# A change to a kernel

A Trainium2 kernel in Tile for eight cores. Each change is traced through the code before it is run; then its result is given, and at the end why.

## The inputs

From the reference program:

~~~python
D_MODEL = 1024
BATCH = 1
SEQ = 512
DEPTH = 2
N_EVEN = (DEPTH + 1) // 2
N_ODD = DEPTH // 2
EPS = 1e-6
S5_WIDTH = D_MODEL // 2
S5_GROUP = 16
S5_GROUPS = S5_WIDTH // S5_GROUP
S5_STATE = 64
DT_MIN = 1e-3
DT_MAX = 1e-1
SWA_HEADS = 8
SWA_HEAD_DIM = 64
SWA_WIDTH = SWA_HEADS * SWA_HEAD_DIM
DILATED_CONFIGS = ((128, 1), (512, 4), (2048, 16))
SWA_BLOCK = 128
ROPE_THETA = 10000.0
EVEN_IN = S5_WIDTH + 3 * SWA_WIDTH
EVEN_MIX = S5_WIDTH + SWA_WIDTH
MLSTM_HEADS = 8
MLSTM_HEAD_DIM = D_MODEL // MLSTM_HEADS
MLSTM_WIDTH = MLSTM_HEADS * MLSTM_HEAD_DIM
MLSTM_CHUNK = 64
CONV_WIDTH = 4
ODD_IN = 4 * MLSTM_WIDTH + 2 * MLSTM_HEADS
MLP_HIDDEN = 4 * D_MODEL
kernel_name = 'hybrid_s5_dilated_swa_mlstm_trunk'
~~~

The reference program's inputs, by name, type and shape, before any split over the cores:

~~~text
x: bfloat16 [1, 512, 1024]
norm_mix_g: bfloat16 [2, 1024]
norm_mlp_g: bfloat16 [2, 1024]
mlp_w1: bfloat16 [2, 1024, 4096]
mlp_w2: bfloat16 [2, 4096, 1024]
ev_w_in: bfloat16 [1, 1024, 2048]
s5_a_re: bfloat16 [1, 32, 64]
s5_a_im: bfloat16 [1, 32, 64]
s5_log_dt: bfloat16 [1, 32]
s5_b_re: bfloat16 [1, 32, 64, 16]
s5_b_im: bfloat16 [1, 32, 64, 16]
s5_c_re: bfloat16 [1, 32, 16, 64]
s5_c_im: bfloat16 [1, 32, 16, 64]
s5_d: bfloat16 [1, 512]
s5_w_glu: bfloat16 [1, 512, 512]
swa_q_g: bfloat16 [1, 64]
swa_k_g: bfloat16 [1, 64]
ev_w_out: bfloat16 [1, 1024, 1024]
od_w_in: bfloat16 [1, 1024, 4112]
od_b_gates: bfloat16 [1, 16]
od_conv_w: bfloat16 [1, 4, 2048]
od_conv_b: bfloat16 [1, 2048]
od_head_g: bfloat16 [1, 1024]
od_w_out: bfloat16 [1, 1024, 1024]
~~~

## The kernel

This version passes the check below. Parts that the changes do not touch are left out, as marked.

~~~python
import math
import numpy as np
import ml_dtypes
import concourse.bass as bass
from concourse import mybir
ALL = ("core_a", "core_b", "hbm")
AF = mybir.ActivationFunctionType
OP = mybir.AluOpType
F32 = mybir.dt.float32
BF = mybir.dt.bfloat16
AX = mybir.AxisListType
# ... lines 12 to 17 stand in the diff
        "mlp_w2": (None, ALL, None),
        "s5_a_re": (None, ALL, None),
        "s5_a_im": (None, ALL, None),
        "s5_log_dt": (None, ALL),
        "s5_b_re": (None, ALL, None, None),
# ... lines 23 to 25 left out
        "s5_d": (None, ALL),
        "s5_w_glu": (None, None, ALL),
        "od_head_g": (None, ALL),
    }
def _tables():
    ident = np.eye(128)
    p = np.arange(128)[:, None]
    j = np.arange(512)[None, :]
    mult = lambda d: ((d >= 0) & (d <= 128)) * 1.0 + ((d >= 0) & (d % 4 == 0)) * 1.0 + ((d >= 0) & (d % 16 == 0)) * 1.0
# ... lines 35 to 43 left out
    blk = (np.arange(128)[:, None] // 64 == np.arange(128)[None, :] // 64) / 64.0
    inv = 10000.0 ** (-np.arange(0, 64, 2) / 64.0)
    ang = inv[np.arange(128) % 32][:, None] * np.arange(512)[None, :]
    tb = np.concatenate([ident, rot, blk], axis=1).astype(ml_dtypes.bfloat16)
    tm = np.concatenate([mb, ctr], axis=1).astype(ml_dtypes.bfloat16)
    um = np.where(f < p, 1e30, 0.0)
    idx = np.concatenate([np.arange(9), 8.0 * np.arange(1, 65)])[None, :] * np.ones((128, 1))
# ... lines 51 to 53 left out
def kernel(tc, ins, outs):
    nc = tc.nc
    out = outs[0]
    V, S, G, T, SY = nc.vector, nc.scalar, nc.gpsimd, nc.tensor, nc.sync
    tbl_b, tbl_m, tbl_i, tbl_f = _tables()
    tb_d = nc.inline_tensor(tbl_b, name="ktb")
# ... lines 60 to 62 left out
    pid = nc.sync.partition_id()
    with tc.sbuf_pool(name="sb", bufs=1) as sb, tc.psum_pool(name="pp", bufs=1) as pp:
        cnt = [0]
        PERS = ("ye", "xn", "xs", "r", "ln", "sq", "xf", "tt", "rl", "h")
        cur = [sb]
        def open_pool(name):
# ... lines 69 to 75 stand in the diff
                return sb.tile(shape, dt, name=f"{nm}{cnt[0]}", tag=nm, bufs=SHARED[nm])
            pool = sb if nm in PERS else cur[0]
            return pool.tile(shape, dt, name=f"{nm}{cnt[0]}")
# ... lines 79 to 128 stand in the diff
        um, idx = idt[:, 0:128], idt[:, 128:201]
        DEP = mybir.DependencyInfo(mybir.DependencyClass.Sync, mybir.DependencyReason.DATA)
        chain = []
        def load(o, i, after=None, depth=3):
            d = SY.dma_start(out=o, in_=i)
            if after is not None:
                tc.add_manual_dep(d.ins, after.ins.name, DEP, reason="phase gate")
            if len(chain) >= depth:
# ... lines 137 to 146 stand in the diff
                load(w1[:, h * 2:(h + 1) * 2], ins["mlp_w1"][l, h * 256:(h + 1) * 256, :].rearrange("(k p) f -> p k f", p=128), after)
            return w1
        def load_w2(l, after):
            w2 = st([128, 4, 1024], BF, "w2_")
# ... lines 151 to 157 stand in the diff
        onesm = sb.tile([128, 128], BF, name="onesm")
        V.memset(onesm[:], 1.0 / 128.0)
        epsb = sb.tile([128, 1], F32, name="epsb")
        V.memset(epsb[:], EPS)
        lneps = sb.tile([128, 1], F32, name="lneps")
        V.memset(lneps[:], math.log(EPS))
        on32 = sb.tile([128, 128], F32, name="on32")
        G.memset(on32[:], 1.0)
        def coll(o, i, **kw):
            with tc.collective(replica_groups=GROUPS, shared_outs=[o], sems=1) as cc:
                (recv,) = cc.sems
                inc = cc.remote_dma_broadcast_einops(o, i, remote_sem=recv, **kw)
                cc.wait_inc(recv, inc, acquire=[o])
        def fold_gain(E, w, gi, a=0, b=8):
            shape = [128, b - a] + list(w.shape[2:])
            g = gbf[:, gi, a:b]
# ... lines 174 to 179 stand in the diff
            p = ps((128, 64))
            for k in range(8):
                T.matmul(p[:], ones[:], sq[:, k, :], start=(k == 0), stop=(k == 7))
            ln = st([128, 64], F32, "ln")
            S.activation(out=ln[:], in_=p[:], func=AF.Ln, scale=1.0 / 1024, bias=epsb[:])
            r = st([128, 64], F32, "r")
            S.activation(out=r[:], in_=ln[:], func=AF.Exp, scale=power)
# ... lines 187 to 209 stand in the diff
            return p.rearrange("p (r f) -> p r f", r=8)
        xbd = st([128, 2, 2, 8, 64], BF, "xbd")
        clb = st([128, 2, 2, 9, 64], BF, "clb")
        G.memset(xbd[:], 0.0)
# ... lines 214 to 259 stand in the diff
        V.tensor_scalar(out=ph[:, 1], in0=ph[:, 0], scalar1=0.25, scalar2=None, op0=OP.add)
        rd = st([128, 2, 2, 73], F32, "rd")
        MAGIC = 12582912.0
# ... lines 263 to 290 stand in the diff
        V.tensor_mul(kr[:], kr[:], k2[:])
        k3, k4 = st([128, 2], F32, "k3"), st([128, 2], F32, "k4")
        V.tensor_mul(k3[:], li, a32[:, 0, :])
        V.tensor_mul(k4[:], lr1[:], a32[:, 1, :])
        V.tensor_sub(ki[:], k3[:], k4[:])
        V.tensor_mul(ki[:], ki[:], k2[:])
        def cmul(E, orr, oi, a_r, a_i, b_r, b_i, shape, neg_im=False):
            t = [st(shape, F32, "cm") for _ in range(4)]
            E.tensor_mul(t[0][:], a_r, b_r)
            E.tensor_mul(t[1][:], a_i, b_i)
            E.tensor_sub(orr, t[0][:], t[1][:])
            E.tensor_mul(t[2][:], a_r, b_i)
            E.tensor_mul(t[3][:], a_i, b_r)
            if neg_im:
                E.tensor_add(t[2][:], t[2][:], t[3][:])
                E.tensor_scalar(out=oi, in0=t[2][:], scalar1=-1.0, scalar2=0.0, op0=OP.mult, op1=OP.add)
            else:
                E.tensor_add(oi, t[2][:], t[3][:])
        bb = st([128, 2, 2, 16], F32, "bb")
        bc2 = lambda a: a.unsqueeze(2).broadcast_to([128, 2, 16])
        b32 = st([128, 2, 2, 16], F32, "b32")
        V.tensor_copy(out=b32[:], in_=braw[:])
        cmul(V, bb[:, 0], bb[:, 1], bc2(kr[:]), bc2(ki[:]), b32[:, 0], b32[:, 1], [128, 2, 16])
# ... lines 314 to 337 stand in the diff
            n = 0
            for i in range(2):
                for j in range(2):
                    n += 1
                    T.matmul(o, xbd[:, i, j, lag, :], clb[:, i, j, 0, :], start=(n == 1), stop=(n == 4 and lag > 0))
            if lag == 0:
# ... lines 344 to 387 stand in the diff
        T.matmul(pm[:], blk64, qsq[:], start=True, stop=True)
        pr = ps()
        T.matmul(pr[:], rotg[:], qk[:], start=True, stop=True)
        lnq = cur[0].tile([128, 512], F32, name="lnq", tag="f2", bufs=2)
        S.activation(out=lnq[:], in_=pm[:], func=AF.Ln, bias=epsb[:])
        rsq = lnq
        S.activation(out=rsq[:], in_=lnq[:], func=AF.Exp, scale=-0.5)
        t1 = st([128, 512], F32, "t1")
        V.tensor_mul(t1[:], qk[:], cosg)
        t2 = cur[0].tile([128, 512], F32, name="t2", tag="f2", bufs=2)
        V.tensor_mul(t2[:], pr[:], sinr)
        V.tensor_add(t1[:], t1[:], t2[:])
        qT = st([64, 512], F32, "qT")
        kT = st([64, 512], F32, "kT")
        V.tensor_mul(qT[:], t1[0:64, :], rsq[0:64, :])
        V.tensor_mul(kT[:], t1[64:128, :], rsq[64:128, :])
        pv = ps((128, 4, 128), BF)
# ... lines 405 to 410 stand in the diff
            for j in range(2):
                for l in range(8):
                    T.matmul(pvs[:, i, j, :], wst[:, i, j, l, :], u3[0:64, :, l], start=(l == 0), stop=(l == 7))
        rc = rotc.unsqueeze(1).broadcast_to([128, 2, 2, 64])
        rsn = rots.unsqueeze(1).broadcast_to([128, 2, 2, 64])
        ma, mb_, vm, zz = (st([128, 2, 2, 64], F32, "s5t") for _ in range(4))
# ... lines 417 to 421 left out
        V.tensor_tensor_scan(out=fl(zz[:]), data0=fl(rho[:]), data1=fl(vm[:]), initial=0.0, op0=OP.mult, op1=OP.add)
# ... lines 423 to 428 left out
        py = ps()
# ... lines 430 to 433 left out
        for l in range(8):
            for i in range(2):
                for j in range(2):
                    n += 1
                    T.matmul(py3[:, 1:64, l], clb[:, i, j, l + 1, :], ss[:, i, j, 0:63], start=False, stop=(n == 32), skip_group_check=True)
        ya = st([64, 512], BF, "ya")
        ge = cur[0].tile([64, 512], F32, name="ge", tag="f2", bufs=2)
        S.activation(out=ge[:], in_=py[0:64, :], func=AF.Square)
        V.tensor_scalar(out=ge[:], in0=ge[:], scalar1=0.044715, scalar2=1.0, op0=OP.mult, op1=OP.add)
        V.tensor_mul(ge[:], ge[:], py[0:64, :])
        V.tensor_scalar(out=ge[:], in0=ge[:], scalar1=-27.0, scalar2=None, op0=OP.max)
        S.activation(out=ge[:], in_=ge[:], func=AF.Exp, scale=-2.0 * math.sqrt(2.0 / math.pi))
        S.activation(out=ge[:], in_=ge[:], func=AF.Ln, bias=1.0)
# ... lines 447 to 453 stand in the diff
            kn = (q + 1) * 128
            psc = ps()
            T.matmul(psc[:, 0:kn], qT[:, q * 128:kn], kT[:, 0:kn], start=True, stop=False)
            T.matmul(psc[:, 0:kn], ident, maskb[:, 384 - 128 * q:512], start=False, stop=True)
            V.tensor_reduce(out=negm[:, q:q + 1], in_=psc[:, 0:kn], axis=AX.X, op=OP.max, negate=True)
            pe = st([128, 4, 128], BF, "pe")
            S.activation(out=pe[:, 0:q + 1, :].rearrange("p a b -> p (a b)"), in_=psc[:, 0:kn], func=AF.Exp, bias=negm[:, q:q + 1])
            ppt = ps((128, 4, 128), BF)
            for k in range(q + 1):
                T.transpose(ppt[:, k, :], pe[:, k, :], ident)
            pT = st([128, 4, 128], BF, "pT")
            V.tensor_mul(pT[:, 0:q + 1, :], ppt[:, 0:q + 1, :], ctr[:, 3 - q:4, :])
            for k in range(q + 1):
                T.matmul(po[:, q * 128:kn], va[:, k, :], pT[:, k, :], start=(k == 0), stop=(k == q))
        ye = st([128, 512], BF, "ye")
        rcd = cur[0].tile([128, 512], F32, name="rcd", tag="f2", bufs=2)
        S.activation(out=rcd[0:64, :], in_=po[0:64, :], func=AF.Ln)
        S.activation(out=rcd[64:128, :], in_=rcd[0:64, :], func=AF.Exp, scale=-1.0)
        V.tensor_mul(ye[64:128, :], po[64:128, :], rcd[64:128, :])
        pz = ps()
# ... lines 474 to 491 stand in the diff
                    d = h * 4 + b
# ... lines 493 to 501 stand in the diff
                    mm = T.matmul(v8(pz[m][:]), w1[:, k, m * 128:(m + 1) * 128], rhs(xa, k), start=(k == 0), stop=False)
                    if k + m == 0 and hook:
                        hook(mm)
            hs = []
            for m in range(4):
                for k in range(4, 8):
                    T.matmul(v8(pz[m][:]), w1[:, k, m * 128:(m + 1) * 128], rhs(xa, k), start=False, stop=(k == 7))
                rl = st([128, 512], F32, "rl")
                S.activation(out=rl[:], in_=pz[m][:], func=AF.Relu)
                h = st([128, 512], BF, "h")
                V.tensor_mul(h[:], pz[m][:], rl[:])
                hs.append(h)
            xn = st([128, 8, 64], F32, "xn")
            xs = [st([128, 4, 64], BF, "xs") for _ in range(2)]
            snds, rcvs = [], []
            for hf in range(2):
                snd = st([128, 8, 4, 64], BF, "snd")
                rcvs.append(st([128, 8, 4, 64], BF, "rcv"))
                for b in range(4):
                    d = hf * 4 + b
                    p = ps()
                    for m in range(4):
                        T.matmul(p[:], w2[:, m, d * 128:(d + 1) * 128], hs[m][:], start=(m == 0), stop=(m == 3))
                    if b % 2 == 0:
                        S.activation(out=snd[:, :, b, :], in_=v8(p[:]), func=AF.Copy)
# ... lines 527 to 551 stand in the diff
        wg = st([128, 8, 2], BF, "wg")
        bg = st([128, 1], BF, "bg")
        def load_odd(mm):
            osrc = ins["od_w_in"][0, :, :].rearrange("(k p) c -> p k c", p=128)
            with nc.allow_non_contiguous_dma(reason="gate columns"):
                for i in range(2):
                    load(wg[:, :, i:i + 1], osrc[:, :, bass.ds(pid + 4096 + 8 * i, 1)], mm)
                    load(bg[i * 64:(i + 1) * 64, 0:1], ins["od_b_gates"][0:1, bass.ds(pid + 8 * i, 1)].broadcast_to([64, 1]))
# ... lines 560 to 566 stand in the diff
        for h in range(4):
            fold_gain(V, owin[:, :, h], 2)
# ... lines 569 to 579 stand in the diff
        def inproj(m, a, b):
            for k in range(a, b):
                mm = T.matmul(v8(pj[m][:]), ws[m][:, k, :], rhs(xa2, k), start=(k == 0), stop=(k == 7))
            return mm
# ... lines 584 to 591 left out
        wout_o = st([128, 8, 1024], BF, "wout")
        load_wout(wout_o, ins["od_w_out"][0, :, :], 1, mo)
        w1_1 = load_w1(1, mo)
        w2_1 = load_w2(1, mo)
# ... lines 596 to 598 left out
        S.activation(out=fa[:], in_=gt[64:128, :], func=AF.Abs, bias=bg32[64:128, :])
        S.activation(out=fa[:], in_=fa[:], func=AF.Exp, scale=-1.0)
        S.activation(out=fa[:], in_=fa[:], func=AF.Ln, bias=1.0)
        fm = st([64, 512], F32, "fm")
        V.tensor_scalar(out=fm[:], in0=gt[64:128, :], scalar1=bg32[64:128, :], scalar2=0.0, op0=OP.add, op1=OP.min)
        Fc = st([64, 512], F32, "Fc")
        V.tensor_tensor_scan(out=Fc[:], data0=fm[:], data1=fa[:], initial=0.0, op0=OP.add, op1=OP.subtract)
        ig = st([64, 512], F32, "ig")
        V.scalar_tensor_tensor(out=ig[:], in0=gt[0:64, :], scalar=bg32[0:64, :], in1=Fc[:], op0=OP.add, op1=OP.subtract)
# ... lines 608 to 611 left out
        V.tensor_scalar(out=acol[:], in0=pac[:], scalar1=-0.5 * math.log(128.0), scalar2=None, op0=OP.add)
        Mx = st([128, 512], F32, "Mx")
        V.tensor_tensor_scan(out=Mx[0:64], data0=ig[:], data1=ig[:], initial=0.0, op0=OP.max, op1=OP.max)
        V.tensor_copy(out=Mx[64:128], in_=Mx[0:64])
        Md = st([128, 4, 128], F32, "Md")
        G.tensor_tensor(out=Md[:], in0=Mx[:].rearrange("p (a b) -> p a b", a=4), in1=um.unsqueeze(1).broadcast_to([128, 4, 128]), op=OP.add)
        fmx = st([64, 512], F32, "fmx")
        G.tensor_tensor(out=fmx[:], in0=Fc[:], in1=Mx[0:64], op=OP.add)
        G.tensor_scalar(out=fmx[:], in0=fmx[:], scalar1=-27.0, scalar2=None, op0=OP.max)
        def decays():
# ... lines 622 to 624 left out
            for s in range(4):
                S.activation(out=Dt[s][:, 0:128], in_=Md[:, s, :], func=AF.Exp, scale=-1.0, bias=acol[:, s:s + 1])
            em = st([128, 512], F32, "em")
            for h in range(2):
                S.activation(out=em[h * 64:(h + 1) * 64], in_=fmx[:], func=AF.Exp, scale=-2.0, bias=lneps[0:64, :])
            return Dt, em
        qkT = []
        for i in range(2):
            qp = st([128, 515], BF, "qp")
            V.memset(qp[:, 0:3], 0.0)
            V.tensor_mul(qp[:, 3:515], pj[1 + i][:], rb2)
            p = ps()
# ... lines 637 to 643 stand in the diff
        pv2 = ps((128, 4, 128), BF)
        for t in range(4):
# ... lines 646 to 652 stand in the diff
        G.tensor_scalar(out=og[:], in0=og[:], scalar1=-43.0, scalar2=None, op0=OP.max)
        S.activation(out=og[:], in_=og[:], func=AF.Exp, scale=-1.0)
        S.activation(out=og[:], in_=og[:], func=AF.Ln, bias=1.0)
        pn, pd = ps(), ps()
        pts = []
        for s in range(4):
            w = 512 - 128 * s
            p = ps()
            T.matmul(p[:, 0:w], qkT[1][:, s * 128:(s + 1) * 128], qkT[0][:, s * 128:512], start=True, stop=True)
# ... lines 662 to 667 left out
        for s in range(4):
            w = 512 - 128 * s
            T.matmul(pd[:, s * 128:512], ones[:], pts[s][:, 0:w], start=(s == 0), stop=(s == 3), skip_group_check=True)
        ddn = st([128, 512], F32, "ddn")
        nsq = st([128, 512], BF, "nsq")
        S.activation(out=nsq[:], in_=pn[:], func=AF.Square)
        pms = ps()
        T.matmul(pms[:], onesm[:], nsq[:], start=True, stop=True)
        S.activation(out=ddn[:], in_=pd[:], func=AF.Square, scale=1e-3)
        V.tensor_max(ddn[:], ddn[:], em[:])
        tot = st([128, 512], F32, "tot")
        V.tensor_add(tot[:], pms[:], ddn[:])
        S.activation(out=tot[:], in_=tot[:], func=AF.Ln)
# ... lines 681 to 709 stand in the diff
~~~

## The check

Each version is built for the chip and then run in the instruction-level simulator with its race detector on. The run must end, and the outputs must be finite and agree with the reference within bounds. A version can fail by a data race, a semaphore race, a deadlock, NaN or inf, wrong values, a read of memory that it has not written, or a refusal by the build. The simulator fills memory that was never written with NaN and refuses most reads of bytes that still belong to an earlier tile. Tile gives a tile its slot at its first write; tiles of one tag take their slots in the order in which the code first writes them, while other ready work may be reordered; a deadlock over slots is found when the kernel is built.

## Change 1, to the kernel above

~~~diff
--- before.py
+++ after.py
@@ -12,6 +12,7 @@
 GROUPS = [list(range(8))]
 EPS = 1e-6
 TWO_PI = 6.283185
+SIN_SET = "silu_and_others"
 def input_shard_spec():
     return {
         "mlp_w1": (None, None, ALL),
@@ -69,7 +70,7 @@
             guard = tc.sbuf_pool(name=name, bufs=1, reuse_waits="tile")
             cur[0] = guard.__enter__()
             return guard
-        SHARED = {"xf": 2, "rcv": 2, "xa": 4, "snd": 2, "rcv": 2, "wout": 2, "rl": 2, "h": 4, "tt": 2, "sq": 1, "ln": 1, "r": 4, "xn": 2, "xs": 4, "cm": 4, "w1_": 1, "w2_": 1}
+        SHARED = {"xf": 2, "yr": 1, "rcv": 2, "xa": 4, "snd": 2, "rcv": 2, "wout": 2, "rl": 2, "h": 4, "tt": 2, "sq": 1, "ln": 1, "r": 4, "xn": 2, "xs": 4, "cm": 4, "w1_": 1, "w2_": 1}
         def st(shape, dt=F32, nm="t"):
             cnt[0] += 1
             if nm in SHARED:
@@ -79,50 +80,48 @@
         def ps(shape=(128, 512), dt=F32, tag="ps", bufs=8):
             cnt[0] += 1
             return pp.tile(list(shape), dt, name=f"ps{cnt[0]}", tag=tag, bufs=bufs)
-        nc.scalar.preload_act_table_set("natural_log_exp_and_others")
         tb = sb.tile([128, tbl_b.shape[1]], BF, name="tb")
-        S.dma_start(out=tb[:], in_=tb_d[:, :])
+        SY.dma_start(out=tb[:], in_=tb_d[:, :])
         ev = open_pool("ev")
         xt = st([128, 4, 1024], BF, "xt")
-        for t in range(4):
-            SY.dma_start(out=xt[:, t, :], in_=ins["x"][0, t * 128:(t + 1) * 128, :])
-        prm = st([49, 128], BF, "prm")
+        for t in range(2):
+            SY.dma_start(out=xt[:, 2 * t:2 * t + 2, :], in_=ins["x"][0, t * 256:(t + 1) * 256, :].rearrange("(t p) d -> p t d", p=128))
+        prm = st([23, 128], BF, "prm")
+        prm2 = st([27, 128], BF, "prm2")
         flat = lambda n: ins[n][:, :, :].flatten()
         rows = lambda a: a.rearrange("(r p) -> r p", p=128)
         S.dma_start(out=prm[0:2, :], in_=rows(flat("s5_a_re")))
         S.dma_start(out=prm[2:4, :], in_=rows(flat("s5_a_im")))
-        S.dma_start(out=prm[4:5, 0:64], in_=ins["swa_q_g"][0:1, :])
-        S.dma_start(out=prm[4:5, 64:128], in_=ins["swa_k_g"][0:1, :])
-        S.dma_start(out=prm[8:24, :], in_=rows(ins["norm_mix_g"][:, :].flatten()))
-        S.dma_start(out=prm[24:40, :], in_=rows(ins["norm_mlp_g"][:, :].flatten()))
-        S.dma_start(out=prm[5:6, :], in_=ins["od_head_g"][0:1, :])
-        S.dma_start(out=prm[6:7, 0:64], in_=ins["s5_d"][0:1, :])
-        S.dma_start(out=prm[6:7, 64:128], in_=ins["s5_d"][0:1, :])
-        for i in range(2):
-            SY.dma_start(out=prm[40 + 4 * i:44 + 4 * i, :], in_=ins["od_conv_w"][0, :, bass.ds(pid * 128 + 1024 * i, 128)])
-            SY.dma_start(out=prm[(7, 48)[i]:(7, 48)[i] + 1, :], in_=ins["od_conv_b"][0:1, bass.ds(pid * 128 + 1024 * i, 128)])
         ldt = st([128, 2], BF, "ldt")
         for g in range(2):
             src = ins["s5_log_dt"][0, :].rearrange("(j g) -> g j", g=2)[g:g + 1, :]
-            S.dma_start(out=ldt[g * 64:(g + 1) * 64, :], in_=src.broadcast_to([64, 2]))
+            G.dma_start(out=ldt[g * 64:(g + 1) * 64, :], in_=src.broadcast_to([64, 2]))
         idt = sb.tile([128, tbl_i.shape[1]], F32, name="idt")
         S.dma_start(out=idt[:], in_=ti_d[:, :])
+        S.dma_start(out=prm[4:20, :], in_=rows(ins["norm_mix_g"][:, :].flatten()))
+        S.dma_start(out=prm[20:21, 0:64], in_=ins["swa_q_g"][0:1, :])
+        S.dma_start(out=prm[20:21, 64:128], in_=ins["swa_k_g"][0:1, :])
         braw = st([128, 2, 2, 16], BF, "braw")
-        craw = st([64, 2, 128], BF, "craw")
+        craw = st([64, 2, 2, 64], BF, "craw")
         for i, n in enumerate(("re", "im")):
             S.dma_start(out=braw[:, i], in_=ins["s5_b_" + n][:, :, :, :].flatten().rearrange("(j p c) -> p j c", p=128, c=16))
-            for h in range(2):
-                S.dma_start(out=craw[:, i, h * 64:(h + 1) * 64], in_=ins["s5_c_" + n][0, :, :, :].rearrange("g c s -> (g c) s"))
+            G.dma_start(out=craw[:, i, 0, :], in_=ins["s5_c_" + n][0, :, :, :].rearrange("g c s -> (g c) s"))
+        G.dma_start(out=prm[21:22, 0:64], in_=ins["s5_d"][0:1, :])
         win = st([128, 8, 256], BF, "win")
         wsrc = ins["ev_w_in"][0, :, :].rearrange("(k p) c -> p k c", p=128)
         for i, b0 in ((2, 0), (3, 1536), (0, 512), (1, 1024)):
             SY.dma_start(out=win[:, :, i * 64:(i + 1) * 64], in_=wsrc[:, :, bass.ds(pid * 64 + b0, 64)])
-        xo = st([64, 1024], BF, "xo")
-        SY.dma_start(out=xo[:], in_=ins["x"][0, bass.ds(pid * 64, 64), :])
         tf = st([128, tbl_f.shape[1]], F32, "tf")
         SY.dma_start(out=tf[:], in_=tf_d[:, :])
         tm = st([128, tbl_m.shape[1]], BF, "tm")
         SY.dma_start(out=tm[:], in_=tm_d[:, :])
+        xo = st([64, 1024], BF, "xo")
+        SY.dma_start(out=xo[:], in_=ins["x"][0, bass.ds(pid * 64, 64), :])
+        SY.dma_start(out=prm2[0:16, :], in_=rows(ins["norm_mlp_g"][:, :].flatten()))
+        SY.dma_start(out=prm2[16:17, :], in_=ins["od_head_g"][0:1, :])
+        for i in range(2):
+            SY.dma_start(out=prm2[17 + 5 * i:21 + 5 * i, :], in_=ins["od_conv_w"][0, :, bass.ds(pid * 128 + 1024 * i, 128)])
+            SY.dma_start(out=prm2[21 + 5 * i:22 + 5 * i, :], in_=ins["od_conv_b"][0:1, bass.ds(pid * 128 + 1024 * i, 128)])
         ident, rot0, blk64 = tb[:, 0:128], tb[:, 128:256], tb[:, 256:384]
         maskb, ctr = tm[:, 0:512], tm[:, 512:1024].rearrange("p (m f) -> p m f", m=4)
         cosr, sinr = tf[:, 0:512], tf[:, 512:1024]
@@ -137,10 +136,11 @@
                 tc.add_manual_dep(d.ins, chain[-depth].ins.name, DEP, reason="few loads in flight")
             chain.append(d)
         def load_wout(w, src, halves, after):
-            for r in range(8):
+            n = 128 // halves
+            for r in range(0, 8, halves):
                 for h in range(halves):
-                    n = 128 // halves
-                    load(w[h * n:(h + 1) * n, r, :], src[h * 512 + r * n:h * 512 + (r + 1) * n, :], after)
+                    a = h * 512 + r * n
+                    load(w[h * n:(h + 1) * n, r:r + halves, :], src[a:a + n * halves, :].rearrange("(r p) d -> p r d", p=n), after)
         def load_w1(l, after):
             w1 = st([128, 8, 512], BF, "w1_")
             for h in range(4):
@@ -151,7 +151,8 @@
             for h in range(4):
                 load(w2[:, h], ins["mlp_w2"][l, h * 128:(h + 1) * 128, :], after)
             return w2
-        prT = sb.tile([128, 49], F32, name="prT")
+        prT = sb.tile([128, 23], F32, name="prT")
+        pr2 = sb.tile([128, 27], F32, name="pr2")
         gbf = sb.tile([128, 4, 8], BF, name="gbf")
         ones = sb.tile([128, 128], BF, name="ones")
         V.memset(ones[:], 1.0)
@@ -174,6 +175,12 @@
             for _ in shape[2:]:
                 g = g.unsqueeze(len(g.shape))
             E.tensor_tensor(out=w[:, a:b], in0=w[:, a:b], in1=g.broadcast_to(shape), op=OP.mult)
+        NOSYNC = mybir.DependencyInfo(mybir.DependencyClass.NoSync, mybir.DependencyReason.DATA)
+        def table(after, name="natural_log_exp_and_others"):
+            t = nc.scalar.preload_act_table_set(name)
+            if after is not None:
+                tc.add_manual_dep(t.ins, after.ins.name, NOSYNC, reason="table order")
+            return t
         def rms(xT, power):
             sq = st([128, 8, 64], BF, "sq")
             S.activation(out=sq[:], in_=xT[:], func=AF.Square)
@@ -187,23 +194,12 @@
             return r
         def bcast(cc, sem, o, i, **kw):
             return cc.remote_dma_broadcast_einops(o, i, remote_sem=sem, **kw)
-        def gather_x(xs, r_fn=None):
-            xa = [st([128, 8, 4, 64], BF, "xa") for _ in range(2)]
-            rb = st([128, 8, 64], F32, "rbc") if r_fn else None
-            outs_ = [o[:] for o in xa] + ([rb[:]] if r_fn else [])
-            r = r_fn() if r_fn else None
-            pat = dict(repeat="R p b f -> S p R b f")
-            with tc.collective(replica_groups=GROUPS, shared_outs=outs_, sems=len(outs_)) as cc:
-                s = cc.sems
-                n0 = bcast(cc, s[0], xa[0][:], xs[0][:], **pat)
-                n1 = bcast(cc, s[1], xa[1][:], xs[1][:], **pat)
-                cc.wait_inc(s[0], n0, acquire=[xa[0][:]])
-                if r_fn:
-                    n2 = bcast(cc, s[2], rb[:], r[:], repeat="R p f -> S p R f")
-                cc.wait_inc(s[1], n1, acquire=[xa[1][:]])
-                if r_fn:
-                    cc.wait_inc(s[2], n2, acquire=[rb[:]])
-            return (xa, rb[:].rearrange("p r f -> p (r f)")) if r_fn else xa
+        def xa_pair():
+            return [st([128, 8, 4, 64], BF, "xa") for _ in range(2)]
+        def block(outs_, sems):
+            return tc.collective(replica_groups=GROUPS, shared_outs=outs_, sems=sems)
+        PAT_X = dict(repeat="R p b f -> S p R b f")
+        PAT_Y = dict(rearrange="R p S f -> S p R f")
         def rhs(xa, k):
             return xa[k // 4][:, :, k % 4, :]
         def v8(p):
@@ -214,46 +210,54 @@
         G.memset(clb[:], 0.0)
         va = st([128, 4, 128], BF, "va")
         G.memset(va[:, :, 0:64], 1.0)
-        pprm = ps((128, 49), BF)
-        T.transpose(pprm[:, 0:49], prm[:], ident[0:49, 0:49])
-        V.tensor_copy(out=prT[:], in_=pprm[:, 0:49])
-        V.tensor_copy(out=gbf[:].rearrange("p (l n) k -> p n l k", l=2), in_=prT[:, 8:40].rearrange("p (n l k) -> p n l k", n=2, l=2))
+        dd = st([128, 64], BF, "dd")
+        V.memset(dd[:], 0.0)
         xaT = st([128, 4, 8, 128], BF, "xaT")
         ssq = st([128, 4], F32, "ssq")
-        for t in range(4):
-            pt = ps((128, 8, 128), BF)
+        xpt = {}
+        def x_transpose(t):
+            xpt[t] = ps((128, 8, 128), BF)
             for k in range(8):
-                T.transpose(pt[:, k, :], xt[:, t, k * 128:(k + 1) * 128], ident)
-            V.tensor_copy(out=xaT[:, t], in_=pt[:])
+                T.transpose(xpt[t][:, k, :], xt[:, t, k * 128:(k + 1) * 128], ident)
+        def x_square(t):
             xsq = cur[0].tile([128, 1024], BF, name=f"xsq{t}", tag="xsq", bufs=1)
-            S.activation(out=xsq[:], in_=xt[:, t, :], func=AF.Square, accum_out=ssq[:, t:t + 1])
-        fold_gain(G, win[:, :, 128:256], 0)
-        rt = st([128, 4], F32, "rt")
-        S.activation(out=rt[:], in_=ssq[:], func=AF.Ln, scale=1.0 / 1024, bias=epsb[:])
-        S.activation(out=rt[:], in_=rt[:], func=AF.Exp, scale=-0.5)
-        dr = cur[0].tile([128, 4, 128], F32, name="dr", tag="f2", bufs=2)
-        for t in range(4):
-            V.tensor_scalar(out=dr[:, t, :], in0=ident, scalar1=rt[:, t:t + 1], scalar2=None, op0=OP.mult)
-        prb = ps()
-        T.matmul(prb[:], on32[:], dr[:].rearrange("p t f -> p (t f)"), start=True, stop=True)
-        rb0t = st([128, 512], F32, "rb0t")
-        S.activation(out=rb0t[:], in_=prb[:], func=AF.Copy)
-        rb0 = rb0t[:]
-        g0 = prT[:, 8:16]
-        wlo = st([128, 8, 128], BF, "wlo")
-        whi = st([128, 8, 128], BF, "whi")
-        V.tensor_tensor(out=whi[:], in0=win[:, :, 0:128], in1=gbf[:, 0, :].unsqueeze(2).broadcast_to([128, 8, 128]), op=OP.mult)
-        for k in range(8):
-            V.scalar_tensor_tensor(out=wlo[:, k], in0=win[:, k, 0:128], scalar=g0[:, k:k + 1], in1=whi[:, k], op0=OP.mult, op1=OP.subtract)
+            return S.activation(out=xsq[:], in_=xt[:, t, :], func=AF.Square, accum_out=ssq[:, t:t + 1])
+        def x_evac(t):
+            if t % 2 == 0:
+                V.tensor_copy(out=xaT[:, t], in_=xpt[t][:])
+            else:
+                S.activation(out=xaT[:, t], in_=xpt[t][:], func=AF.Copy)
+        manual = tc.manual_schedule(engines={mybir.EngineType.PE, mybir.EngineType.Activation, mybir.EngineType.DVE})
+        manual.__enter__()
+        table(None)
+        x_transpose(0)
+        x_evac(0)
+        x_square(0)
+        x_transpose(1)
+        x_evac(1)
+        pprm = ps((128, 64), BF)
+        T.transpose(pprm[:, 0:22], prm[0:22, :], ident[0:22, 0:22])
+        V.tensor_copy(out=prT[:, 0:22], in_=pprm[:, 0:22])
+        V.tensor_copy(out=gbf[:].rearrange("p (l n) k -> p n l k", l=2)[:, 0], in_=prT[:, 4:20].rearrange("p (l k) -> p l k", l=2))
         a32 = st([128, 3, 2], F32, "a32")
         V.tensor_copy(out=a32[:, 0:2, :], in_=prT[:, 0:4].rearrange("p (a j) -> p a j", a=2))
         V.tensor_copy(out=a32[:, 2, :], in_=ldt[:])
         dt = st([128, 2], F32, "dt")
         S.activation(out=dt[:], in_=a32[:, 2, :], func=AF.Exp)
+        k0, k1, k2, kr, ki = (st([128, 2], F32, "kk") for _ in range(5))
+        V.tensor_mul(k0[:], a32[:, 0, :], a32[:, 0, :])
+        V.tensor_mul(k1[:], a32[:, 1, :], a32[:, 1, :])
+        V.tensor_add(k0[:], k0[:], k1[:])
+        V.reciprocal(out=k2[:], in_=k0[:])
         ar = st([128, 2], F32, "ar")
         V.tensor_mul(ar[:], a32[:, 0, :], dt[:])
         th = st([128, 2], F32, "th")
         V.scalar_tensor_tensor(out=th[:], in0=a32[:, 1, :], scalar=1.0 / (2 * math.pi), in1=dt[:], op0=OP.mult, op1=OP.mult)
+        ex = st([128, 2, 9], F32, "ex")
+        for j in range(2):
+            S.activation(out=ex[:, j, :], in_=idx[:, 0:9], func=AF.Exp, scale=ar[:, j:j + 1])
+        table(None, SIN_SET)
+        x_square(1)
         ph = st([128, 2, 2, 73], F32, "ph")
         for j in range(2):
             V.tensor_scalar(out=ph[:, 0, j, :], in0=idx, scalar1=th[:, j:j + 1], scalar2=None, op0=OP.mult)
@@ -263,28 +267,26 @@
         V.tensor_scalar(out=rd[:], in0=ph[:], scalar1=MAGIC, scalar2=None, op0=OP.add)
         V.tensor_scalar(out=rd[:], in0=rd[:], scalar1=MAGIC, scalar2=None, op0=OP.subtract)
         V.tensor_sub(ph[:], ph[:], rd[:])
-        ex = st([128, 2, 9], F32, "ex")
-        for j in range(2):
-            S.activation(out=ex[:, j, :], in_=idx[:, 0:9], func=AF.Exp, scale=ar[:, j:j + 1])
         sc = st([128, 2, 2, 73], F32, "sc")
         S.activation(out=sc[:], in_=ph[:], func=AF.Sin, scale=TWO_PI)
-        nc.scalar.preload_act_table_set("natural_log_exp_and_others")
+        x_transpose(2)
+        x_evac(2)
+        x_transpose(3)
+        x_evac(3)
+        x_square(2)
+        x_square(3)
+        table(None)
+        rt = st([128, 4], F32, "rt")
+        S.activation(out=rt[:], in_=ssq[:], func=AF.Ln, scale=1.0 / 1024, bias=epsb[:])
+        S.activation(out=rt[:], in_=rt[:], func=AF.Exp, scale=-0.5)
         lp = st([128, 2, 2, 9], F32, "lp")
         V.tensor_mul(lp[:, 0], ex[:], sc[:, 1, :, 0:9])
         V.tensor_mul(lp[:, 1], ex[:], sc[:, 0, :, 0:9])
         rho = st([128, 2, 2, 64], F32, "rho")
-        for i in range(2):
-            V.tensor_copy(out=rho[:, i], in_=ex[:, :, 8:9].broadcast_to([128, 2, 64]))
-        V.memset(rho[:, :, :, 0:1], 0.0)
         rotc, rots = sc[:, 1, :, 9:73], sc[:, 0, :, 9:73]
         lr1 = st([128, 2], F32, "lr1")
         V.tensor_scalar(out=lr1[:], in0=lp[:, 0, :, 1], scalar1=-1.0, scalar2=None, op0=OP.add)
         li = lp[:, 1, :, 1]
-        k0, k1, k2, kr, ki = (st([128, 2], F32, "kk") for _ in range(5))
-        V.tensor_mul(k0[:], a32[:, 0, :], a32[:, 0, :])
-        V.tensor_mul(k1[:], a32[:, 1, :], a32[:, 1, :])
-        V.tensor_add(k0[:], k0[:], k1[:])
-        V.reciprocal(out=k2[:], in_=k0[:])
         V.tensor_mul(k0[:], lr1[:], a32[:, 0, :])
         V.tensor_mul(k1[:], li, a32[:, 1, :])
         V.tensor_add(kr[:], k0[:], k1[:])
@@ -314,24 +316,69 @@
         xc = st([128, 2, 2, 8, 16], BF, "xc")
         lpb = lambda i, a, b: lp[:, i, :, a:b].unsqueeze(3).broadcast_to([128, 2, b - a, 16])
         bbb = lambda i, n: i.unsqueeze(2).broadcast_to([128, 2, n, 16])
-        cmul(G, xc[:, 0], xc[:, 1], lpb(0, 0, 8), lpb(1, 0, 8), bbb(bb[:, 0], 8), bbb(bb[:, 1], 8), [128, 2, 8, 16])
+        cmul(V, xc[:, 0], xc[:, 1], lpb(0, 0, 8), lpb(1, 0, 8), bbb(bb[:, 0], 8), bbb(bb[:, 1], 8), [128, 2, 8, 16])
+        for g in range(2):
+            h = slice(g * 64, (g + 1) * 64)
+            for j in range(2):
+                c0 = (2 * j + g) * 16
+                V.tensor_copy(out=xbd[h, :, j, :, c0:c0 + 16], in_=xc[h, :, j])
+        fold_gain(G, win[:, :, 128:256], 0)
+        whi = st([128, 8, 128], BF, "whi")
+        V.tensor_tensor(out=whi[:], in0=win[:, :, 0:128], in1=gbf[:, 0, :].unsqueeze(2).broadcast_to([128, 8, 128]), op=OP.mult)
+        wlo = st([128, 8, 128], BF, "wlo")
+        for k in range(8):
+            V.scalar_tensor_tensor(out=wlo[:, k], in0=win[:, k, 0:128], scalar=prT[:, 4 + k:5 + k], in1=whi[:, k], op0=OP.mult, op1=OP.subtract)
+        dr = cur[0].tile([128, 4, 128], F32, name="dr", tag="f2", bufs=2)
+        G.tensor_tensor(out=dr[:], in0=ident.unsqueeze(1).broadcast_to([128, 4, 128]), in1=rt[:].unsqueeze(2).broadcast_to([128, 4, 128]), op=OP.mult)
+        wst = st([64, 2, 2, 8, 128], BF, "wst")
+        pws = {}
+        def w_transpose(i, j):
+            pws[i, j] = ps((64, 8, 128), BF)
+            for l in range(8):
+                T.transpose(pws[i, j][:, l, :], xbd[:, i, j, 7 - l, :], ident)
+        pq, pu = ps(), ps()
+        v4 = lambda p: p.rearrange("p (t f) -> p t f", t=4)
+        for k in range(8):
+            m0 = T.matmul(v4(pu[:]), win[:, k, 128:256], xaT[:, :, k, :], start=(k == 0), stop=(k == 7))
+        prb = ps()
+        T.matmul(prb[:], on32[:], dr[:].rearrange("p t f -> p (t f)"), start=True, stop=True)
+        rb0t = st([128, 512], F32, "rb0t")
+        S.activation(out=rb0t[:], in_=prb[:], func=AF.Copy)
+        rb0 = rb0t[:]
+        w_transpose(0, 0)
+        w_transpose(1, 0)
+        S.activation(out=wst[:, 0, 0], in_=pws[0, 0][:], func=AF.Copy)
+        uv = st([128, 512], BF, "uv")
+        V.tensor_mul(uv[:], pu[:], rb0)
+        for k in range(8):
+            T.matmul(v4(pq[:]), whi[:, k, :], xaT[:, :, k, :], start=(k == 0), stop=False)
+            T.matmul(v4(pq[:]), wlo[:, k, :], xaT[:, :, k, :], start=False, stop=(k == 7))
+        w_transpose(0, 1)
+        w_transpose(1, 1)
+        V.tensor_copy(out=wst[:, 1, 0], in_=pws[1, 0][:])
+        S.activation(out=wst[:, 0, 1], in_=pws[0, 1][:], func=AF.Copy)
+        qk = st([128, 512], F32, "qk")
+        V.tensor_mul(qk[:], pq[:], rb0)
+        V.tensor_copy(out=wst[:, 1, 1], in_=pws[1, 1][:])
+        for i in range(2):
+            V.tensor_copy(out=rho[:, i], in_=ex[:, :, 8:9].broadcast_to([128, 2, 64]))
+        V.memset(rho[:, :, :, 0:1], 0.0)
+        manual.__exit__(None, None, None)
+        G.tensor_copy(out=craw[:, :, 1, :], in_=craw[:, :, 0, :])
         pc = ps((128, 2, 64), BF)
         for i in range(2):
-            T.transpose(pc[:, i, :], craw[:, i, :], ident[0:64, 0:64])
+            T.transpose(pc[:, i, :], craw[:, i].rearrange("p a b -> p (a b)"), ident[0:64, 0:64])
         cc32 = st([128, 2, 2, 16], F32, "cc32")
         for g in range(2):
             V.tensor_copy(out=cc32[g * 64:(g + 1) * 64], in_=pc[g * 64:(g + 1) * 64].rearrange("p i (j g c) -> p i j g c", j=2, g=2)[:, :, :, g, :])
         clc = st([128, 2, 2, 9, 16], BF, "clc")
-        cmul(V, clc[:, 0], clc[:, 1], lpb(0, 0, 9), lpb(1, 0, 9), bbb(cc32[:, 0], 9), bbb(cc32[:, 1], 9), [128, 2, 9, 16], neg_im=True)
+        cmul(G, clc[:, 0], clc[:, 1], lpb(0, 0, 9), lpb(1, 0, 9), bbb(cc32[:, 0], 9), bbb(cc32[:, 1], 9), [128, 2, 9, 16], neg_im=True)
         for g in range(2):
             h = slice(g * 64, (g + 1) * 64)
             for j in range(2):
                 c0 = (2 * j + g) * 16
-                G.tensor_copy(out=xbd[h, :, j, :, c0:c0 + 16], in_=xc[h, :, j])
-                V.tensor_copy(out=clb[h, :, j, :, c0:c0 + 16], in_=clc[h, :, j])
-        dd = st([128, 64], BF, "dd")
-        V.memset(dd[:], 0.0)
-        V.tensor_scalar(out=dd[0:64, :], in0=ident[0:64, 0:64], scalar1=prT[0:64, 6:7], scalar2=None, op0=OP.mult)
+                G.tensor_copy(out=clb[h, :, j, :, c0:c0 + 16], in_=clc[h, :, j])
+        V.tensor_scalar(out=dd[0:64, :], in0=ident[0:64, 0:64], scalar1=prT[0:64, 21:22], scalar2=None, op0=OP.mult)
         pk = ps()
         for lag in range(8):
             o = pk[0:64, lag * 64:(lag + 1) * 64]
@@ -344,44 +391,13 @@
                 T.matmul(o, dd[:], ident[:, 0:64], start=False, stop=True)
         kall = st([64, 8, 64], BF, "kall")
         S.activation(out=kall[:], in_=pk[0:64].rearrange("p (l c) -> p l c", l=8), func=AF.Copy)
-        wst = st([64, 2, 2, 8, 128], BF, "wst")
-        for i in range(2):
-            for j in range(2):
-                pw = ps((64, 8, 128), BF)
-                for l in range(8):
-                    T.transpose(pw[:, l, :], xbd[:, i, j, 7 - l, :], ident)
-                if j == 0:
-                    S.activation(out=wst[:, i, j], in_=pw[:], func=AF.Copy)
-                else:
-                    V.tensor_copy(out=wst[:, i, j], in_=pw[:])
         g32 = st([128, 1], F32, "g32")
-        V.tensor_copy(out=g32[64:128, :], in_=prT[64:128, 4:5])
-        V.tensor_scalar(out=g32[0:64, :], in0=prT[0:64, 4:5], scalar1=0.125, scalar2=None, op0=OP.mult)
+        V.tensor_copy(out=g32[64:128, :], in_=prT[64:128, 20:21])
+        V.tensor_scalar(out=g32[0:64, :], in0=prT[0:64, 20:21], scalar1=0.125, scalar2=None, op0=OP.mult)
         cosg = cosr
         V.tensor_scalar(out=cosg, in0=cosr, scalar1=g32[:], scalar2=None, op0=OP.mult)
         rotg = st([128, 128], F32, "rotg")
         V.tensor_scalar(out=rotg[:], in0=rot0, scalar1=g32[:], scalar2=None, op0=OP.mult)
-        pq, pu = ps(), ps()
-        v4 = lambda p: p.rearrange("p (t f) -> p t f", t=4)
-        for k in range(8):
-            m0 = T.matmul(v4(pu[:]), win[:, k, 128:256], xaT[:, :, k, :], start=(k == 0), stop=(k == 7))
-        uv = st([128, 512], BF, "uv")
-        V.tensor_mul(uv[:], pu[:], rb0)
-        for k in range(8):
-            T.matmul(v4(pq[:]), whi[:, k, :], xaT[:, :, k, :], start=(k == 0), stop=False)
-            T.matmul(v4(pq[:]), wlo[:, k, :], xaT[:, :, k, :], start=False, stop=(k == 7))
-        qk = st([128, 512], F32, "qk")
-        V.tensor_mul(qk[:], pq[:], rb0)
-        x0T = sb.tile([128, 8, 64], F32, name="x0T")
-        pt0 = ps((128, 8, 64), BF)
-        for k in range(8):
-            T.transpose(pt0[:, k, :], xo[:, k * 128:(k + 1) * 128], ident[0:64, 0:64])
-        V.tensor_copy(out=x0T[:], in_=pt0[:])
-        wglu = sb.tile([64, 8, 64], BF, name="wglu")
-        load(wglu[:], ins["s5_w_glu"][0, :, :].rearrange("(r p) c -> p r c", p=64), m0)
-        wout_e = st([128, 8, 1024], BF, "wout")
-        load_wout(wout_e, ins["ev_w_out"][0, :, :], 2, m0)
-        w1_0 = load_w1(0, m0)
         qsq = st([128, 512], BF, "qsq")
         S.activation(out=qsq[:], in_=qk[:], func=AF.Square)
         pm = ps()
@@ -405,6 +421,20 @@
         for t in range(4):
             T.transpose(pv[:, t, :], uv[:, t * 128:(t + 1) * 128], ident)
         S.activation(out=va[:, :, 64:128], in_=pv[:, :, 64:128], func=AF.Copy)
+        x0T = sb.tile([128, 8, 64], F32, name="x0T")
+        pt0 = ps((128, 8, 64), BF)
+        for k in range(8):
+            T.transpose(pt0[:, k, :], xo[:, k * 128:(k + 1) * 128], ident[0:64, 0:64])
+        V.tensor_copy(out=x0T[:], in_=pt0[:])
+        pprm2 = ps((128, 64), BF)
+        T.transpose(pprm2[:, 0:27], prm2[:], ident[0:27, 0:27])
+        V.tensor_copy(out=pr2[:], in_=pprm2[:, 0:27])
+        V.tensor_copy(out=gbf[:].rearrange("p (l n) k -> p n l k", l=2)[:, 1], in_=pr2[:, 0:16].rearrange("p (l k) -> p l k", l=2))
+        wglu = sb.tile([64, 8, 64], BF, name="wglu")
+        load(wglu[:], ins["s5_w_glu"][0, :, :].rearrange("(r p) c -> p r c", p=64), m0)
+        wout_e = st([128, 8, 1024], BF, "wout")
+        load_wout(wout_e, ins["ev_w_out"][0, :, :], 2, m0)
+        w1_0 = load_w1(0, m0)
         u3 = uv[:].rearrange("p (c l) -> p c l", l=8)
         pvs = ps((128, 2, 2, 64))
         for i in range(2):
@@ -447,7 +477,12 @@
         S.activation(out=ge[:], in_=ge[:], func=AF.Exp, scale=-1.0)
         V.tensor_mul(ya[:], ge[:], py[0:64, :])
         yall = st([64, 8, 512], BF, "w2_")
-        coll(yall[:], ya[:], repeat="R p f -> S p R f")
+        yr = st([128, 8, 64], BF, "yr")
+        xa1 = xa_pair()
+        blk_a = block([yall[:], yr[:], xa1[0][:], xa1[1][:]], 4)
+        cc = blk_a.__enter__()
+        n = bcast(cc, cc.sems[0], yall[:], ya[:], repeat="R p f -> S p R f")
+        cc.wait_inc(cc.sems[0], n, acquire=[yall[:]])
         po = ps()
         negm = st([128, 4], F32, "negm")
         for q in range(4):
@@ -474,18 +509,19 @@
         for r in range(8):
             mg = T.matmul(pz[0:64, :], wglu[:, r, :], yall[:, r, :], start=(r == 0), stop=(r == 7))
         tz = st([64, 512], BF, "tz")
-        S.activation(out=tz[:], in_=pz[0:64, :], func=AF.Tanh, scale=0.5)
+        tz_i = S.activation(out=tz[:], in_=pz[0:64, :], func=AF.Tanh, scale=0.5)
         V.tensor_scalar(out=tz[:], in0=tz[:], scalar1=0.5, scalar2=0.5, op0=OP.mult, op1=OP.add)
         V.tensor_mul(ye[0:64, :], tz[:], ya[:])
-        nc.scalar.preload_act_table_set("natural_log_exp_and_others")
+        table(tz_i)
         fold_gain(V, w1_0, 1, 0, 4)
         fold_gain(V, w1_0, 1, 4, 8)
         w2_0 = load_w2(0, mg)
-        def out_proj(y, w, xT):
-            yr = st([128, 8, 64], BF, "yr")
-            coll(yr[:], y[:].rearrange("p (s f) -> p s f", s=8), rearrange="R p S f -> S p R f")
+        def out_proj(cc, sems, y, yr, w, xT, xa):
+            n = bcast(cc, sems[0], yr[:], y[:].rearrange("p (s f) -> p s f", s=8), **PAT_Y)
+            cc.wait_inc(sems[0], n, acquire=[yr[:]])
             xn = st([128, 8, 64], F32, "xn")
             xs = [st([128, 4, 64], BF, "xs") for _ in range(2)]
+            inc = []
             for h in range(2):
                 p = ps((128, 4, 64))
                 for b in range(4):
@@ -493,9 +529,12 @@
                     for r in range(8):
                         T.matmul(p[:, b, :], w[:, r, d * 128:(d + 1) * 128], yr[:, r, :], start=(r == 0), stop=(r == 7))
                 V.tensor_add(xs[h][:], p[:], xT[:, h * 4:(h + 1) * 4, :])
+                inc.append(bcast(cc, sems[1 + h], xa[h][:], xs[h][:], **PAT_X))
                 V.tensor_add(xn[:, h * 4:(h + 1) * 4, :], p[:], xT[:, h * 4:(h + 1) * 4, :])
-            return xn, xs
-        def mlp(xa, w1, w2, r2, xT, last, hook=None):
+            for h in range(2):
+                cc.wait_inc(sems[1 + h], inc[h], acquire=[xa[h][:]])
+            return xn
+        def mlp(xa, w1, w2, r2, xT, shared, after_half, last, hook=None):
             pz = [ps() for _ in range(4)]
             for k in range(4):
                 for m in range(4):
@@ -527,25 +566,26 @@
                     else:
                         V.tensor_copy(out=snd[:, :, b, :], in_=v8(p[:]))
                 snds.append(snd)
-            with tc.collective(replica_groups=GROUPS, shared_outs=[o[:] for o in rcvs], sems=2) as cc:
-                inc = [bcast(cc, cc.sems[h], rcvs[h][:], snds[h][:], rearrange="R p S b f -> S p R b f") for h in range(2)]
-                for h in range(2):
-                    cc.wait_inc(cc.sems[h], inc[h], acquire=[rcvs[h][:]])
+            blk = block([o[:] for o in rcvs] + shared, 2 + len(shared))
+            cc = blk.__enter__()
+            inc = [bcast(cc, cc.sems[h], rcvs[h][:], snds[h][:], rearrange="R p S b f -> S p R b f") for h in range(2)]
             for hf in range(2):
                 rcv = rcvs[hf]
+                cc.wait_inc(cc.sems[hf], inc[hf], acquire=[rcv[:]])
                 p = ps((128, 4, 64))
                 for r in range(8):
                     T.matmul(p[:], ident, rcv[:, r], start=(r == 0), stop=(r == 7))
                 t = st([128, 4, 64], F32, "tt")
                 V.tensor_mul(t[:], p[:], r2[:].unsqueeze(1).broadcast_to([128, 4, 64]))
                 V.tensor_add(xs[hf][:], t[:], xT[:, hf * 4:(hf + 1) * 4, :])
+                after_half(cc, hf, xs[hf])
                 if not last:
                     V.tensor_add(xn[:, hf * 4:(hf + 1) * 4, :], t[:], xT[:, hf * 4:(hf + 1) * 4, :])
-            return xn, xs
+            return xn, blk, cc
+        x1T = out_proj(cc, cc.sems[1:4], ye, yr, wout_e, x0T, xa1)
+        blk_a.__exit__(None, None, None)
         ev.__exit__(None, None, None)
         cur[0] = sb
-        x1T, xs1 = out_proj(ye, wout_e, x0T)
-        xa1 = gather_x(xs1)
         r1 = rms(x1T, -1.0)
         od = open_pool("od")
         owin = st([128, 8, 4, 128], BF, "owin")
@@ -560,7 +600,19 @@
             for i in range(4):
                 for h in range(2):
                     load(owin[:, h * 4:(h + 1) * 4, i, :], osrc[:, h * 4:(h + 1) * 4, bass.ds(pid * 128 + i * 1024, 128)])
-        x2T, xs2 = mlp(xa1, w1_0, w2_0, r1, x1T, False, load_odd)
+        xa2 = xa_pair()
+        rbc = st([128, 8, 64], F32, "rbc")
+        inc2 = []
+        def send_x2(cc, h, xs):
+            inc2.append(bcast(cc, cc.sems[2 + h], xa2[h][:], xs[:], **PAT_X))
+        x2T, blk_b, cc = mlp(xa1, w1_0, w2_0, r1, x1T, [xa2[0][:], xa2[1][:], rbc[:]], send_x2, False, load_odd)
+        cc.wait_inc(cc.sems[2], inc2[0], acquire=[xa2[0][:]])
+        r2 = rms(x2T, -0.5)
+        inc2.append(bcast(cc, cc.sems[4], rbc[:], r2[:], repeat="R p f -> S p R f"))
+        cc.wait_inc(cc.sems[3], inc2[1], acquire=[xa2[1][:]])
+        cc.wait_inc(cc.sems[4], inc2[2], acquire=[rbc[:]])
+        blk_b.__exit__(None, None, None)
+        rb2 = rbc[:].rearrange("p r f -> p (r f)")
         wgr = st([128, 8, 2, 64], BF, "wgr")
         fold_gain(V, wg, 2)
         V.tensor_copy(out=wgr[:], in_=wg[:].unsqueeze(3).broadcast_to([128, 8, 2, 64]))
@@ -569,11 +621,10 @@
         cdg = st([128, 2, 4, 128], BF, "cdg")
         for i in range(2):
             for j in range(4):
-                V.tensor_scalar(out=cdg[:, i, j, :], in0=ident, scalar1=prT[:, 40 + 4 * i + j:41 + 4 * i + j], scalar2=None, op0=OP.mult)
-        cb = [prT[:, 7:8], prT[:, 48:49]]
+                V.tensor_scalar(out=cdg[:, i, j, :], in0=ident, scalar1=pr2[:, 17 + 5 * i + j:18 + 5 * i + j], scalar2=None, op0=OP.mult)
+        cb = [pr2[:, 21:22], pr2[:, 26:27]]
         bg32 = st([128, 1], F32, "bg32")
         V.tensor_copy(out=bg32[:], in_=bg[:, 0:1])
-        xa2, rb2 = gather_x(xs2, lambda: rms(x2T, -0.5))
         wg2 = wgr[:].rearrange("p k i c -> p k (i c)")
         ws = [wg2, owin[:, :, 0], owin[:, :, 1], owin[:, :, 2], owin[:, :, 3]]
         pj = [ps() for _ in range(5)]
@@ -637,7 +688,7 @@
             for j in range(4):
                 T.matmul(p[:], cdg[:, i, j, :], qp[:, j:j + 512], start=(j == 0), stop=(j == 3))
             o = st([128, 512], BF, "qko")
-            S.activation(out=o[:], in_=p[:], func=AF.Silu, bias=cb[i])
+            silu = S.activation(out=o[:], in_=p[:], func=AF.Silu, bias=cb[i])
             qkT.append(o)
         vt = st([128, 512], BF, "vt")
         V.tensor_mul(vt[:], pj[3][:], rb2)
@@ -646,7 +697,7 @@
             T.transpose(pv2[:, t, :], vt[:, t * 128:(t + 1) * 128], ident)
         v2 = st([128, 4, 128], BF, "v2")
         V.tensor_copy(out=v2[:], in_=pv2[:])
-        nc.scalar.preload_act_table_set("natural_log_exp_and_others")
+        table(silu)
         Dt, em = decays()
         og = st([128, 512], F32, "og")
         V.tensor_mul(og[:], pj[4][:], rb2)
@@ -681,29 +732,28 @@
         V.scalar_tensor_tensor(out=tot[:], in0=tot[:], scalar=0.5, in1=og[:], op0=OP.mult, op1=OP.add)
         S.activation(out=tot[:], in_=tot[:], func=AF.Exp, scale=-1.0)
         y2 = st([128, 512], BF, "ye")
-        V.scalar_tensor_tensor(out=y2[:], in0=pn[:], scalar=prT[:, 5:6], in1=tot[:], op0=OP.mult, op1=OP.mult)
+        V.scalar_tensor_tensor(out=y2[:], in0=pn[:], scalar=pr2[:, 16:17], in1=tot[:], op0=OP.mult, op1=OP.mult)
         od.__exit__(None, None, None)
         cur[0] = sb
         fold_gain(V, w1_1, 3, 0, 4)
         fold_gain(V, w1_1, 3, 4, 8)
-        x3T, xs3 = out_proj(y2, wout_o, x2T)
-        xa3 = gather_x(xs3)
+        yr2 = st([128, 8, 64], BF, "yr")
+        xa3 = xa_pair()
+        with block([yr2[:], xa3[0][:], xa3[1][:]], 3) as cc:
+            x3T = out_proj(cc, cc.sems, y2, yr2, wout_o, x2T, xa3)
         r3 = rms(x3T, -1.0)
-        _, xs4 = mlp(xa3, w1_1, w2_1, r3, x3T, True)
-        xfs = []
         xg = st([64, 2, 8, 512], BF, "wout")
-        xgs = [xg[:, h] for h in range(2)]
-        for h in range(2):
+        inc4 = []
+        def send_out(cc, h, xs):
             pf = ps((64, 4, 128), BF)
             for k in range(4):
-                T.transpose(pf[:, k, :], xs4[h][:, k, :], ident)
+                T.transpose(pf[:, k, :], xs[:, k, :], ident)
             xf = st([64, 512], BF, "xf")
             V.tensor_copy(out=xf[:], in_=pf[:].rearrange("p a b -> p (a b)"))
-            xfs.append(xf)
-        with tc.collective(replica_groups=GROUPS, shared_outs=[xg[:]], sems=2) as cc:
-            inc = [bcast(cc, cc.sems[h], xgs[h], xfs[h][:], repeat="R p f -> S p R f") for h in range(2)]
-            for h in range(2):
-                cc.wait_inc(cc.sems[h], inc[h], acquire=[xgs[h]])
+            inc4.append(bcast(cc, cc.sems[2 + h], xg[:, h], xf[:], repeat="R p f -> S p R f"))
+        _, blk_d, cc = mlp(xa3, w1_1, w2_1, r3, x3T, [xg[:, 0], xg[:, 1]], send_out, True)
         for h in range(2):
-            eng = (SY, S)[h]
-            eng.dma_start(out=out[0, :, h * 512:(h + 1) * 512].rearrange("(r f) d -> f r d", f=64), in_=xgs[h])
+            cc.wait_inc(cc.sems[2 + h], inc4[h], acquire=[xg[:, h]])
+        blk_d.__exit__(None, None, None)
+        for h in range(2):
+            (SY, S)[h].dma_start(out=out[0, :, h * 512:(h + 1) * 512].rearrange("(r f) d -> f r d", f=64), in_=xg[:, h])
~~~

### Trace

1. The hunks in diff order.
 - `SIN_SET` and the tag `"yr": 1` are added.
 - The prologue DMAs move queues. `prm` shrinks from 49 rows to 23, and `prm2` has 27 rows.
 - `craw` becomes [64,2,2,64], with one half loaded and the other copied.
 - `load_wout` coalesces its row blocks.
 - `prT` is [128,23] and `pr2` is [128,27].
 - `table()` adds NoSync edges. `gather_x` becomes `xa_pair`, `block` and two patterns.
 - A `manual_schedule` region orders PE, ACT and DVE, with its PSUM tiles on tag `ps` (8 slots).
 - The S5 setup is reordered and split between V and G.
 - `x0T`, `pprm2` and the weight loads move after `va`.
 - `blk_a` (4 sems), the `mlp` blocks (2 plus extras) and the final block merge the collectives.
 - The conv, bias and head-gain columns move to `pr2`.

2. `prm2` coverage. Rows 0..15 take `norm_mlp_g` and row 16 takes `od_head_g`. For i=0, rows 17..20 take the conv weights and row 21 the bias; for i=1, rows 22..25 and row 26. That makes 27 rows of 128 columns. The later reads `pr2[:, 17 + 5 * i + j]`, `pr2[:, 21:22]`, `pr2[:, 26:27]` and `pr2[:, 16:17]` name the matching columns.

3. `prm` coverage. Rows 0..1 and 2..3 take the `s5_a` parts and rows 4..19 `norm_mix_g`. Row 20 takes `swa_q_g` in columns 0:64 and `swa_k_g` in 64:128. Row 21 takes only `G.dma_start(out=prm[21:22, 0:64], in_=ins["s5_d"][0:1, :])`. The old code wrote `s5_d` twice, into `prm[6:7, 0:64]` and `prm[6:7, 64:128]`; the second write has no successor. Row 22 is unwritten too. Does anything read row 21, columns 64..127?

4. The reader is `T.transpose(pprm[:, 0:22], prm[0:22, :], ident[0:22, 0:22])`. It takes 22 partitions and all 128 columns, so 64 bf16 elements of row 21 are read with no writer. No memset of `prm` is printed, and `prm` sits early in the prologue in the newly opened `ev` pool. The simulator fills such bytes with NaN.

5. How far does the NaN go? By position it lands in `pprm[64:128, 21]`, and `V.tensor_copy(out=prT[:, 0:22], in_=pprm[:, 0:22])` carries it into `prT[64:128, 21]`. The named consumer, `scalar1=prT[0:64, 21:22]`, reads only the lower half. With a pure data movement, the NaN would therefore stay out of the outputs. The Trainium skill's TensorE page describes the transpose as a matmul in transpose mode, `out = in.T @ identity`. It does not say whether NaN stays in its own element. As an arithmetic sum, NaN times zero would spoil columns 0..21 of partitions 64..127, including the `norm_mix` gains. In either case NaN is in an operand and in an instruction result.

6. `gbf` indices. `(l n)` with `[:, 0]` writes rows 0 and 2 from `prT[:, 4:20]`, and `[:, 1]` writes rows 1 and 3 from `pr2[:, 0:16]`. The early fold uses row 0; `fold_gain(V, w1_0, 1, ...)` comes after the second write. `prT[:, 4 + k:5 + k]` is layer 0's mix gain. These names match their writers.

7. Can the manual region wait on itself?
 - PE order: transposes 0 and 1, `pprm`, transposes 2 and 3, `pu`, `prb`, `pws` 00 and 10, `pq`, `pws` 01 and 11.
 - First PSUM writes: `xpt0`, `xpt1`, `pprm`, `xpt2`, `xpt3`, `pu`, `prb`, `pws00` fill eight slots. `pws10` reuses the slot freed by `x_evac(0)`, and `pq` the slot of `xpt1`, freed by the ACT evacuation.
 - ACT reaches the `prb` copy after squares 2 and 3 and the `rt` pair. G forms `dr` from `rt`.
 - DVE writes `xbd`, `whi` and `wlo` before `uv`, which waits on `prb`. `prb` follows `pu`, and `pu` needs the G fold of `win`, which needs only `gbf`.
 - `pws00` needs `xbd`, already issued on DVE. The graph has no cycle.

8. Engine legality. G's new work uses SBUF only: `dr` from `ident` and `rt`, the `craw` copy, the `clc` products and the `clb` placement. `cc32` is first evacuated by V from `pc`. Each (128,8,128) bf16 PSUM tile is 8*128*2 = 2048 bytes, exactly one bank.

9. Activation tables. `table(None, SIN_SET)` precedes Square and `AF.Sin`. Whether that named set holds Sin is not printed. The Trainium skill's ScalarE page says the compiler normally inserts a load when a function is missing, so this line supports no failure.

10. `load_wout`. With halves=2, n=64 and r=0,2,4,6, each load moves 128 source rows into two r slots of 64 partitions. At r=6, h=1 the start is 512+384=896 and the end 1024. With halves=1 the eight loads are unchanged in meaning.

11. Semaphores.
 - `blk_a` uses index 0 for `yall`, then `cc.sems[1:4]` for `yr` and the two `xa` halves.
 - Block b has 2+3 sems: 0 and 1 for `rcv`, 2 and 3 for `xa2`, 4 for `rbc`.
 - The last block has 2+2. Within a block, each increment has its own index and one matching wait, so sharing does not arise there.

12. Buffer lifetimes. Tag `xa` has four slots: `xa1` and `xa2` take them, and `xa3` takes `xa1`'s after the first `mlp`. `yr2` takes `yr`'s single slot after the first projection. `xg` follows `wout_e` on tag `wout`. In `mlp`, each `rcv` wait stands before the identity matmuls that read that half. How a collective block holds its outputs internally is not printed; these lines show no cycle.

13. Forecast. The only certain defect found is the missing upper half of `prm` row 21. It is met on every schedule, at the transpose before any collective, and shows as NaN in `pprm` and `prT`. The unwritten read is the cause and NaN is its symptom under the simulator's fill, so a report as an unwritten read is the near alternative. A pass remains possible only if the unused NaN is confined and not checked. The forecast is failure by NaN on the way.

Verdict before the run: it produces NaN or inf (chance of passing: 30 in 100).

### Result

The version produced NaN or inf.

~~~text
concourse.bass_interp.WorkerFailure: Worker process crashed during simulation: 1 (exit code 1), 2 (exit code 1), 4 (exit code 1), 5 (exit code 1), 6 (exit code 1), 7 (exit code 1), 8 (exit code 1)
Worker 1 raised bass_rust.NonfiniteError: ps19_194 has 64 nan elements, 2.272727272727273%
(The other workers' errors are in this exception's `raised`, and on stderr.)
~~~

## Trying a fix

Steps 3 and 4 found this fault: row 21 of `prm` lacks columns 64 to 127. The message's 64 NaN elements are 2.2727 percent of 128*22 = 2816, exactly the size of `pprm[:, 0:22]`. The second `s5_d` load must return; all 27 rows of `prm2` are covered.

~~~diff
--- before.py
+++ after.py
@@ -108,4 +108,5 @@
             G.dma_start(out=craw[:, i, 0, :], in_=ins["s5_c_" + n][0, :, :, :].rearrange("g c s -> (g c) s"))
         G.dma_start(out=prm[21:22, 0:64], in_=ins["s5_d"][0:1, :])
+        G.dma_start(out=prm[21:22, 64:128], in_=ins["s5_d"][0:1, :])
         win = st([128, 8, 256], BF, "win")
         wsrc = ins["ev_w_in"][0, :, :].rearrange("(k p) c -> p k c", p=128)
~~~

The added load writes the only 64 elements that the 22-row transpose reads without a writer, so `pprm` becomes finite. It adds one DMA and no memory. The run stopped before any collective, so a fault in the merged blocks, the manual order or the sine table set could still show. No such fault is visible in the printed lines, which favours a pass. Chance of passing: 77 in 100.

The patched version passed the check.

The passing run confirms that the added load cures the fault: the transpose `T.transpose(pprm[:, 0:22], prm[0:22, :], ident[0:22, 0:22])` no longer reads unwritten elements, and no later fault shows in the check; the patched version was not run on a chip. The patch gives up only the change's saving of one small load. It adds no manual ordering edge; the transpose now also waits for the added load, because it reads what that load writes. No other printed place needs mending.

## Why change 1 failed

The deciding rule comes from the check and the message: never-written memory holds NaN, and a NaN in what an instruction such as this `V.tensor_copy` reads, here `pprm[:, 0:22]`, stops the run, whether or not the value is used later. Before the change, the loads into `prm[6:7, 0:64]` and `prm[6:7, 64:128]` filled both halves of the row.

On a chip those bytes would be leftovers in an unused half column, so only the checker objects. That rests on the transpose keeping each element in its own place.

The trace in hindsight. The forecast was right. Steps 3 and 4 decided it.

Step 5 left open whether NaN spreads. The result settles that for the simulator: the spread that the step describes would give 64 × 22 = 1408 NaN elements, far more than were reported. Step 13's near alternative, a report of an unwritten read, is settled too.

Step 7 is false in "which needs only `gbf`": `fold_gain` also reads `win[:, :, 128:256]`, which two of the four `SY.dma_start` loads of `win` fill. This does not add a cycle.

Steps 9 and 12 left the table set's contents and the collective block's internals open, since neither is printed. The patched version keeps those lines and passes.

To carry over. When a change drops one of two loads that fill a packed row, check every instruction that reads the whole row, such as a transpose, and not only the final consumer of the value: the simulator's check rejects NaN in lanes that nothing uses.
